# A change to a kernel

A Trainium2 kernel in Tile. Each change is traced through the code before it is run; then its result is given, and at the end why.

## The inputs

From the reference program:

~~~python
D_MODEL = 2048
BATCH = 1
SEQ = 256
DEPTH = 2
CHUNK = 64
Q_BLOCK = 128
N_MIXERS = 2
CONV_WIDTH = 31
N_HEADS = 16
QK_NOPE_DIM = 128
QK_ROPE_DIM = 64
V_HEAD_DIM = 128
Q_LORA_RANK = 512
KV_LORA_RANK = 512
D_FF = 4 * D_MODEL
ROPE_THETA = 10000.0
NORM_EPS = 1e-6
LN_EPS = 1e-5
N_CONV_LAYERS = (DEPTH + 1) // 2
N_MLA_LAYERS = DEPTH // 2
kernel_name = "hybrid_conformer_conv_mla_sqrelu_trunk"
_drawn_inputs = setup_inputs
def setup_inputs(seed: int = 0) -> dict:
    key = jax.random.key(seed)
    ks = iter(jax.random.split(key, 32))
    f32 = jnp.float32
    def dense(shape, fan_in):
        return jax.random.normal(next(ks), shape, f32) * (fan_in ** -0.5)
    def gain(shape):
        return 1.0 + 0.02 * jax.random.normal(next(ks), shape, f32)
    def bias(shape):
        return 0.02 * jax.random.normal(next(ks), shape, f32)
    Nc, Nm, D = N_CONV_LAYERS, N_MLA_LAYERS, D_MODEL
    x = jax.random.normal(next(ks), (BATCH, SEQ, D), f32)
    positions = jnp.broadcast_to(jnp.arange(SEQ, dtype=jnp.int32)[None, :], (BATCH, SEQ))
    return {
        "x": x,
        "positions": positions,
        "norm_mixer_g": gain((DEPTH, D)),
        "norm_mlp_g": gain((DEPTH, D)),
        "conv_w_pw1": dense((Nc, D, 2 * D), D),
        "conv_b_pw1": bias((Nc, 2 * D)),
        "conv_w_dw": dense((Nc, CONV_WIDTH, D), CONV_WIDTH),
        "conv_b_dw": bias((Nc, D)),
        "conv_ln_g": gain((Nc, D)),
        "conv_ln_b": bias((Nc, D)),
        "conv_w_pw2": dense((Nc, D, D), D),
        "conv_b_pw2": bias((Nc, D)),
        "mla_w_in": dense((Nm, D, Q_LORA_RANK + KV_LORA_RANK + QK_ROPE_DIM), D),
        "mla_q_norm_g": gain((Nm, Q_LORA_RANK)),
        "mla_kv_norm_g": gain((Nm, KV_LORA_RANK)),
        "mla_w_q_up": dense((Nm, Q_LORA_RANK, N_HEADS * (QK_NOPE_DIM + QK_ROPE_DIM)), Q_LORA_RANK),
        "mla_w_kv_up": dense((Nm, KV_LORA_RANK, N_HEADS * (QK_NOPE_DIM + V_HEAD_DIM)), KV_LORA_RANK),
        "mla_w_o": dense((Nm, N_HEADS * V_HEAD_DIM, D), N_HEADS * V_HEAD_DIM),
        "mlp_w1": dense((DEPTH, D, D_FF), D),
        "mlp_w2": dense((DEPTH, D_FF, D), D_FF),
        "final_norm_g": gain((D,)),
    }
def setup_inputs(seed=0):
    import zlib
    import numpy as np
    out = dict(_drawn_inputs(seed))
    spreads = {}
    factors = {'norm_mixer_g': 4.019,
     'conv_b_pw1': 4.105,
     'conv_ln_g': 3.94,
     'conv_ln_b': 4.626,
     'conv_b_pw2': 2.671,
     'mla_q_norm_g': 8.0,
     'mla_kv_norm_g': 8.0,
     'final_norm_g': 2.905}
    for name, (base, spread) in spreads.items():
        noise = np.random.default_rng([zlib.crc32(name.encode()), seed]).standard_normal(out[name].shape)
        drawn = base * np.exp(spread * noise) if base else spread * noise
        out[name] = __import__('jax').numpy.asarray(drawn.astype(out[name].dtype))
    for name, factor in factors.items():
        out[name] = (out[name] * factor).astype(out[name].dtype)
    return out
~~~

## The kernel

This version passes the check below. Parts that the changes do not touch are left out, as marked.

~~~python
import math
from contextlib import ExitStack
from fractions import Fraction
import concourse.bass as bass
import concourse.tile as tile
from concourse import mybir
from concourse._compat import with_exitstack
from concourse.masks import make_identity
F32 = mybir.dt.float32
F32R = mybir.dt.float32r
BF16 = mybir.dt.bfloat16
I32 = mybir.dt.int32
AF = mybir.ActivationFunctionType
ALU = mybir.AluOpType
AX = mybir.AxisListType
P = 128
D = 2048
KC = D // P
T = 2
S = T * P
FF = 4 * D
NB = 512
NNB = D // NB
W = 31
PAD = W - 1
H = 16
DN = 128
DR = 64
DV = 128
QR = 512
KR = 512
CHUNK = 64
HALVES = 2
PAD_CONST = 24
PAD_SMALL = 32
PAD_RIGHT = 48
PAD_KV = 8
PAD_O = 56
WB = 6
LOOK = WB // 2 - 1
LAST_PE = 22
SIDE = 2
LAST_SIDE = (3, 6, 4)
JOIN = 14
LEAD = 7
REST = (16, 18, 22)
LAST_REST = (20, 17, 0)
FILL_AT = (5, 15)
SEVENS = ((1, 3, 5, 7, 9, 11, 13),) * 3 + ((0, 2, 4, 6, 8, 10, 12),)
N_WARM = 14
N_WARM_LN = (8, 26, 14)
EPS = 1e-6
LN_EPS = 1e-5
SCALE = (DN + DR) ** -0.5
NEG = -1.0e30
TWO_PI = 2.0 * math.pi
def two_pi_parts(n, bits=6):
    rest = Fraction("6.283185307179586476925286766559005768394338798750")
    parts, lsb = [], Fraction(1, 8)
    for _ in range(n):
        q = (rest // lsb) * lsb
        parts.append(float(q))
        rest -= q
        lsb /= 1 << bits
    return parts
PI_PARTS = two_pi_parts(9)
@with_exitstack
def trunk_kernel(
    ctx: ExitStack,
    tc: tile.TileContext,
    x: bass.AP,
# ... lines 72 to 93 left out
):
    nc = tc.nc
    PSUM = bass.MemoryType.PSUM
    const = ctx.enter_context(tc.tile_pool(name="const", bufs=1))
    main = ctx.enter_context(tc.tile_pool(name="main", bufs=1))
    wpool = ctx.enter_context(tc.tile_pool(name="wpool", bufs=2))
    small = ctx.enter_context(tc.tile_pool(name="small", bufs=2))
    psum, psum_cx = {}, [ExitStack()]
    def repool(name, **banks):
        psum_cx[0].close()
        psum_cx[0] = ExitStack()
        psum.clear()
        for kind, n in banks.items():
            psum[kind] = psum_cx[0].enter_context(tc.tile_pool(name=kind + name, bufs=n, space=PSUM, reuse_waits="tile"))
    ctx.callback(lambda: psum_cx[0].close())
    const.tile([P, PAD_CONST], F32, name="pad_const")
    small.tile([P, PAD_SMALL], F32, tag="pad_small", name="pad_small", bufs=1)
    edge = ctx.enter_context(tc.tile_pool(name="edge", bufs=1, side="right"))
    pad_right = edge.tile([P, PAD_RIGHT], F32, name="pad_right")
    nc.gpsimd.memset(pad_right, 0.0)
    uid = [0]
    def nm(s):
        uid[0] += 1
        return f"{s}_{uid[0]}"
    def acc_tile():
        return psum["acc"].tile([P, NB], F32, tag="acc", name=nm("acc"))
    def tr_tile():
        return psum["tr"].tile([P, NB], F32, tag="tr", name=nm("tr")) if "tr" in psum else acc_tile()
    def load(srcs, nj):
        raw = wpool.tile([P, nj, sum(src.shape[-1] for src in srcs)], F32, tag="raw", name=nm("raw"), bufs=3)
        at = 0
        for src in srcs:
            nc.sync.dma_start(raw[:, :, at : at + src.shape[-1]], src)
            at += src.shape[-1]
        return raw
    def split_half(raw, h, eng):
        _, nj, cols = raw.shape
        js = slice(h * nj // 2, (h + 1) * nj // 2)
        hi = wpool.tile([P, nj // 2, cols], F32R, tag="hi", name=nm("hi"), bufs=WB)
        lo = wpool.tile([P, nj // 2, cols], F32R, tag="lo", name=nm("lo"), bufs=WB)
        nc.scalar.activation(hi, raw[:, js, :], AF.Copy)
        eng.tensor_tensor(lo, raw[:, js, :], hi.bitcast(F32), op=ALU.subtract)
        return hi, lo
    def split(raw, eng):
        half = raw.shape[1] // 2
        parts = [split_half(raw, h, eng) for h in range(2)]
        def at_j(j):
            hi, lo = parts[j // half]
            return hi[:, j % half, :], lo[:, j % half, :]
        return at_j
    def load_split(srcs, nj):
        return split(load(srcs, nj), nc.vector)
    def rows(w, k0, nk, c0, n):
        return w[k0 * P : (k0 + nk) * P, c0 : c0 + n].rearrange(
            "(j p) n -> p j n", p=P
        )
    def mm3(ps, sh, sl, mh, ml, start, stop):
        nc.tensor.matmul(ps, sh, mh, start=start, stop=False)
        nc.tensor.matmul(ps, sl, mh, start=False, stop=False)
        nc.tensor.matmul(ps, sh, ml, start=False, stop=stop)
    def hi_part(ps, hi, scale=1.0):
        nc.scalar.activation(hi, ps, AF.Copy, scale=scale)
    def lo_part(ps, hi, lo, scale=None):
        if scale is None:
            nc.vector.tensor_tensor(lo, ps, hi.bitcast(F32), op=ALU.subtract)
        else:
            nc.vector.scalar_tensor_tensor(
                out=lo, in0=ps, scalar=scale, in1=hi.bitcast(F32), op0=ALU.mult, op1=ALU.subtract
            )
    def rsqrt(ms, n, eps, name):
        v = small.tile([P, n], F32, tag=f"v{name}", name=nm("v"))
        y = small.tile([P, n], F32, tag=f"y{name}", name=nm("y"))
        t = small.tile([P, n], F32, tag=f"t{name}", name=nm("t"))
        nc.vector.tensor_scalar(v, ms, scalar1=eps, scalar2=None, op0=ALU.add)
        nc.scalar.activation(t, v, AF.Sqrt)
        nc.vector.reciprocal(y, t)
        nc.vector.scalar_tensor_tensor(out=t, in0=y, scalar=-0.5, in1=y, op0=ALU.mult, op1=ALU.mult)
        nc.vector.tensor_tensor(t, t, v, op=ALU.mult)
        nc.vector.scalar_tensor_tensor(out=y, in0=t, scalar=1.5, in1=y, op0=ALU.add, op1=ALU.mult)
        return y
    def warm(fn):
        w = small.tile([P, 1], F32, tag="warm", name=nm("warm"))
        nc.scalar.activation(w, ident[:, 0:1], fn)
    def keep_warm(src, n):
        pt = acc_tile()
        for i in range(n):
            nc.tensor.transpose(pt[:, i % 4 * P : (i % 4 + 1) * P], src, ident)
    def rms_rstd(ssq, n_parts, dim, name):
        ms = small.tile([P, T], F32, tag=f"ms{name}", name=nm("ms"))
        if n_parts > 1:
            nc.vector.tensor_reduce(ms, ssq, axis=AX.X, op=ALU.add)
            nc.vector.tensor_scalar(ms, ms, scalar1=1.0 / dim, scalar2=None, op0=ALU.mult)
        else:
            nc.vector.tensor_scalar(ms, ssq[:, :, 0], scalar1=1.0 / dim, scalar2=None, op0=ALU.mult)
        return rsqrt(ms, T, EPS, name)
    def to_T(src, k0, hi, lo, gain, pt=None):
# ... lines 190 to 197 left out
        ps = [pt[:, j * S : (j + 1) * S] for j in range(2)]
# ... lines 199 to 203 left out
    xs = main.tile([P, T, D], F32, name="xs")
# ... lines 205 to 212 left out
    ident = const.tile([P, P], F32, name="ident")
    make_identity(nc, ident)
    def stage_rows(pool, srcs, queue):
        stage = pool.tile([P, P], F32, tag="stage", name=nm("stage"), bufs=6)
        at = 0
        for v, r in srcs:
            queue.dma_start(stage[at : at + r, :], v.rearrange("a (c p) -> (a c) p", p=P))
            at += r
        return stage
    def turn(dst, stage):
        n = dst.shape[-1]
        pt = tr_tile()
        nc.tensor.transpose(pt[:, :n], stage[:n, :], ident[:n, :n])
        nc.vector.tensor_copy(dst, pt[:, :n])
    n_vecs, n_vecs2 = (sum(r for _, r in v) for v in (vec_rows, vec_rows2))
    vecs = const.tile([P, n_vecs], F32, name="vecs")
    vecs2 = const.tile([P, n_vecs2], F32, name="vecs2")
# ... lines 230 to 234 left out
    def right_pool(name, bufs):
        xt_cx[0].close()
        xt_cx[0] = ExitStack()
        return xt_cx[0].enter_context(tc.tile_pool(name=name, bufs=bufs, side="right", reuse_waits="tile"))
    ctx.callback(lambda: xt_cx[0].close())
    def open_xt(name):
        pool = right_pool(name, 1)
        xt[:] = [
            pool.tile([P, KC // NNB, 2 * S], F32R, name=nm("xt")) for _ in range(NNB)
        ]
# ... lines 245 to 248 left out
    scratch = main.tile([P, NB], F32, name="scratch")
    xh_kt = lambda k, t: xh(k)[:, t * P : (t + 1) * P]
    xl_kt = lambda k, t: xl(k)[:, t * P : (t + 1) * P]
    def residual_stage(last, gain, r_scale=None):
        ssq = small.tile([P, T, NNB], F32, tag="ssq", name=nm("ssq")) if last else None
        def add(n, ps, t):
            sl = slice(n * NB, (n + 1) * NB)
            if r_scale is None:
                nc.vector.tensor_tensor(xs[:, t, sl], ps[t], xs[:, t, sl], op=ALU.add)
            else:
                nc.vector.scalar_tensor_tensor(
                    out=xs[:, t, sl], in0=ps[t], scalar=r_scale[:, t : t + 1], in1=xs[:, t, sl],
                    op0=ALU.mult, op1=ALU.add,
                )
        def prepare(n, only=None):
            sl = slice(n * NB, (n + 1) * NB)
            if last:
                if gain is not None:
                    for j in range(2):
                        to_T(xs, 4 * n + 2 * j, xh, xl, gain)
                for t in range(T) if only is None else [only]:
                    nc.scalar.activation(scratch, xs[:, t, sl], AF.Square, accum_out=ssq[:, t, n : n + 1])
        return ssq, add, prepare
    def product_A(w, k_lo, nk, hi, lo, add, prepare, blocks=range(NNB), due=(), finish=None, before=None):
        due = list(due)
        for n in blocks:
# ... lines 275 to 277 left out
            def products(u, t):
                for j in range(4):
                    k = 4 * u + j
                    mm3(ps[t], hi(k, t), lo(k, t), *wjs[u](j), k == 0, k == nk - 1)
            for u in range(nk // 4):
                wjs.append(load_split([rows(w, k_lo + 4 * u, 4, n * NB, NB)], 4))
                if u < nk // 4 - n_end:
                    for j in range(4):
                        k = 4 * u + j
                        for t in range(T):
                            mm3(ps[t], hi(k, t), lo(k, t), *wjs[u](j), k == 0, k == nk - 1)
                while due:
                    prepare(due.pop(0))
                if u == 0 and n_end:
                    before()
# ... lines 293 to 299 left out
            else:
                for t in range(T):
                    add(n, ps, t)
                due.append(n)
        while due:
            prepare(due.pop(0))
    NPAIR = FF // P // HALVES // 2
    N_SEVEN = len(SEVENS[0])
    A11, A22, A12, S3, S1, S2, S4 = range(7)
    class Unit:
        def __init__(self, src, nj, chunks):
            self.src, self.nj, self.chunks = src, nj, chunks
    class Chunk:
        def __init__(self, prep, run, after=(), now=None, flush=False):
            self.prep, self.run, self.after, self.now, self.flush = prep, run, after, now, flush
    def hi_lo(n):
        return [wpool.tile([P, n, NB], F32R, tag=c, name=nm(c), bufs=WB) for c in ("hi", "lo")]
    def split_into(parts, src):
        nc.scalar.activation(parts[0], src, AF.Copy)
        nc.vector.tensor_tensor(parts[1], src, parts[0].bitcast(F32), op=ALU.subtract)
    def stream(units, todo):
        raws, parts, late = {}, {}, []
        def start(u):
            if u < len(units):
                raws[u] = load([units[u].src], units[u].nj)
        chunks = [(u, c) for u, unit in enumerate(units) for c in range(len(unit.chunks))]
        done = [0]
        def prep():
            n = done[0]
            if n == len(chunks):
                return
            done[0] += 1
            u, c = chunks[n]
            held = late[:]
            late.clear()
            if units[u].chunks[c].flush:
                while held:
                    held.pop(0)()
            more = units[u].chunks[c].prep(raws[u], parts.setdefault(u, {}))
            if more is not None:
                late.append(more)
            for fn in held:
                fn()
            if c == units[u].last_read:
                start(u + 3)
        for u in range(3):
            start(u)
        for n, (u, c) in enumerate(chunks):
            while done[0] < min(n + WB, len(chunks)):
                prep()
                if todo:
                    todo.pop(0)()
            if done[0] == len(chunks):
                while late:
                    late.pop(0)()
                for fn in todo[: 2 if n < len(chunks) - 1 else None]:
                    todo.remove(fn)
                    fn()
            chunk = units[u].chunks[c]
            chunk.run(parts[u])
            if chunk.now is not None:
                chunk.now()
            todo += chunk.after
        while todo:
            todo.pop(0)()
    def mlp(layer, ssq, next_gain, finish=None, before=None, last_w1=None):
        w1, w2 = mlp_w1[layer], mlp_w2[layer]
        units, nkh = [], FF // P // HALVES
        r2 = small.tile([P, T], F32, tag="r2", name=nm("r2"))
        made_stage, pre = [], []
        def up_unit(hs, c0, u, ps, after):
            def chunk(h):
                def prep(raw, parts):
                    parts[h] = hi_lo(2)
                    split_into(parts[h], raw[:, 2 * h : 2 * h + 2, :])
                def run(parts):
                    if not ps:
                        ps.extend(acc_tile() for _ in range(4))
                    wh, wl = parts.pop(h)
                    for j in range(2):
                        k = 4 * u + 2 * h + j
                        for b in range(4):
                            bs = slice(b * P, (b + 1) * P)
                            nc.tensor.matmul(ps[b], wh[:, j, bs], xhl(k), start=k == 0, stop=False)
                            nc.tensor.matmul(ps[b][:, :S], wl[:, j, bs], xh(k), start=False, stop=k == KC - 1)
                return Chunk(prep, run, after if h == 1 else [])
            unit = Unit(rows(w1, 4 * u, 4, c0, NB), 4, [chunk(h) for h in range(2)])
            unit.last_read = 1
            return unit
        def up_steps(mp, hs, sevens, p, ps, b2):
            held = {}
            def square():
                v = mp.tile([P, 2, S], F32, tag="v", name=nm("v"), bufs=2)
                for b in range(2):
                    nc.scalar.activation(v[:, b, :], ps[2 * b2 + b][:, S:], AF.Copy)
                for b in range(2):
                    nc.vector.tensor_tensor(v[:, b, :], ps[2 * b2 + b][:, :S], v[:, b, :], op=ALU.add)
                if p in sevens:
                    f = mp.tile([P, 8, P], F32, tag="W", name=nm("W"), bufs=1)
                    nc.vector.scalar_tensor_tensor(
                        out=f[:, 0:4, :].rearrange("p (b t) n -> p b (t n)", b=2), in0=v, scalar=0.0, in1=v,
                        op0=ALU.max, op1=ALU.mult,
                    )
                    nc.gpsimd.tensor_tensor(
                        f[:, 4:6, :], f[:, 0:1, :].broadcast_to([P, 2, P]), f[:, 1:3, :], op=ALU.subtract
                    )
                    nc.gpsimd.tensor_tensor(f[:, 6, :], f[:, 1, :], f[:, 5, :], op=ALU.subtract)
                    nc.gpsimd.tensor_tensor(f[:, 7, :], f[:, 3, :], f[:, 6, :], op=ALU.subtract)
                    held["src"], shape, tag, n = f[:, 1:8, :], [P, 7, P], "s", N_SEVEN
                else:
                    nc.vector.scalar_tensor_tensor(out=v, in0=v, scalar=0.0, in1=v, op0=ALU.max, op1=ALU.mult)
                    held["src"], shape, tag, n = v, [P, 2, S], "g", NPAIR - N_SEVEN
                held["hl"] = [mp.tile(shape, F32R, tag=tag + c, name=nm(tag + c), bufs=n) for c in "hl"]
            def part():
                hs[p] = held["hl"]
                split_into(hs[p], held["src"])
            return square, part
        def down_units(mp, hs, sevens, hf, n2):
            last_seven = max(sevens)
            last = hf == HALVES - 1
            if last and not made_stage:
                made_stage.append(residual_stage(True, next_gain, r2))
            nssq, _, prepare = made_stage[0] if last else (None, None, None)
            na, nb = 2 * n2, 2 * n2 + 1
            banks, seen = {}, set()
            outs = {(1, nb): "P2", (1, na): "Q3", (0, nb): "P4", (0, na): "Q0"}
            tail = last and n2 == NNB // 2 - 1 and finish is not None
            kept = []
            def xs_add(n, src, t):
                sl = slice(n * NB, (n + 1) * NB)
                nc.vector.scalar_tensor_tensor(
                    out=xs[:, t, sl], in0=src, scalar=r2[:, t : t + 1], in1=xs[:, t, sl], op0=ALU.mult, op1=ALU.add
                )
            def mm(name, sh, sl, mh, ml, stop):
                if name not in banks:
                    banks[name] = acc_tile()
                mm3(banks[name], sh, sl, mh, ml, name not in seen, stop)
                seen.add(name)
            def plain(p, k, part, n, t):
                gh, gl = (a[:, k, t * P : (t + 1) * P] for a in hs[p])
                bs = n - na
                mm(outs[t, n], gh, gl, part[0][:, bs, :], part[1][:, bs, :], p == NPAIR - 1 and k == 1)
            def early():
                s1, s5 = (mp.tile([P, NB], F32, tag="v", name=nm("v"), bufs=2) for _ in range(2))
                uv = mp.tile([P, 2, NB], F32, tag="W", name=nm("W"), bufs=1)
                u, v = uv[:, 0, :], uv[:, 1, :]
                def first():
                    nc.scalar.activation(s1, banks["P1"], AF.Copy)
                    nc.scalar.activation(s5, banks["Q5"], AF.Copy)
                    nc.vector.tensor_tensor(u, s1, banks["Q6"], op=ALU.subtract)
                    nc.vector.tensor_tensor(v, u, banks["Q7"], op=ALU.subtract)
                def second():
                    xs_add(nb, s1, 1)
                    xs_add(nb, v, 0)
                    nc.gpsimd.tensor_tensor(u, s5, u, op=ALU.subtract)
                    nc.gpsimd.tensor_tensor(v, s5, v, op=ALU.subtract)
                def third():
                    xs_add(na, u, 1)
                    xs_add(na, v, 0)
                return [first, second, third]
            def end():
                for t, n in ((0, nb), (1, nb), (1, na), (0, na)):
                    xs_add(n, banks[outs[t, n]], t)
                if last:
                    pre.extend((prepare, n) for n in (na, nb))
            def finale():
                before(nssq)
                for t in range(T):
                    for n in (nb, na):
                        for p, parts in kept:
                            for k in range(2):
                                plain(p, k, parts[k], n, t)
                        xs_add(n, banks[outs[t, n]], t)
                        prepare(n, t)
                    finish(nssq, t)
            def next_prepare():
                if pre:
                    fn, n = pre.pop(0)
                    fn(n)
            def plain_unit(p):
                def chunk(k):
                    def prep(raw, parts):
                        parts[k] = hi_lo(2)
                        split_into(parts[k], raw[:, k, :].rearrange("p (b n) -> p b n", b=2))
                    def run(parts):
                        if tail and p > last_seven:
                            if k == 0:
                                kept.append((p, parts))
                            if p == NPAIR - 1 and k == 1:
                                finale()
                            return
                        for t in range(T):
                            for n in (na, nb):
                                plain(p, k, parts[k], n, t)
                    after = []
                    if p == NPAIR - 2 and last and n2 == NNB // 2 - 1:
                        after = [next_prepare]
                    if k == 1 and p == NPAIR - 1 and not tail:
                        return Chunk(prep, run, now=end)
                    return Chunk(prep, run, after)
                return [chunk(k) for k in range(2)], 1
            def seven_unit(p):
                x, tt = [], []
                gh_gl = lambda f: (a[:, f, :] for a in hs[p])
                def run(names):
                    def fn(parts):
                        for name, f, key, i in names:
                            part = parts[key]
                            mm(name, *gh_gl(f), part[0][:, i, :], part[1][:, i, :],
                               p == last_seven and name in ("P1", "Q5", "Q6", "Q7"))
                    return fn
                def one(raw, parts):
                    x.append(raw.rearrange("p j (b n) -> p (j b) n", b=2))
                    tt.append(mp.tile([P, 2, NB], F32, tag="T", name=nm("T"), bufs=1))
                    parts["one"] = hi_lo(1)
                    nc.vector.tensor_tensor(
                        tt[0], x[0][:, 0:1, :].broadcast_to([P, 2, NB]), x[0][:, 1:3, :], op=ALU.add
                    )
                    split_into(parts["one"], x[0][:, 1:2, :])
                def two(raw, parts):
                    parts["two"] = hi_lo(2)
                    split_into(parts["two"], x[0][:, 2:4, :])
                def t13(raw, parts):
                    parts["t13"] = hi_lo(2)
                    split_into(parts["t13"], tt[0])
                    for i in range(2):
                        nc.vector.tensor_tensor(tt[0][:, i, :], tt[0][:, 0, :], x[0][:, 2 + i, :], op=ALU.add)
                def t24(raw, parts):
                    parts["t24"] = hi_lo(2)
                    return lambda: split_into(parts["t24"], tt[0])
                return [
                    Chunk(one, run([("P1", A11, "one", 0)]), flush=True),
                    Chunk(two, run([("Q3", S4, "two", 0), ("P2", A12, "two", 1)])),
                    Chunk(t13, run([("Q5", S1, "t13", 0), ("Q7", S3, "t13", 1)])),
                    Chunk(
                        t24, run([("Q6", S2, "t24", 0), ("P4", A22, "t24", 1)]),
                        now=todo_early if p == last_seven else None,
                    ),
                ], 2
            def todo_early():
                first, *others = early()
                first()
                todo[:0] = others
            made = []
            for p in range(NPAIR):
                chunks, last_read = seven_unit(p) if p in sevens else plain_unit(p)
                unit = Unit(rows(w2, hf * nkh + 2 * p, 2, na * NB, 2 * NB), 2, chunks)
                unit.last_read = last_read
                made.append(unit)
            return made
        with ExitStack() as cx:
            mp = cx.enter_context(tc.tile_pool(name=f"mp{layer}", bufs=1, reuse_waits="tile"))
            todo = []
            def norm():
                r = rms_rstd(ssq, NNB, D, "n")
                nc.vector.tensor_tensor(r2, r, r, op=ALU.mult)
            for hf in range(HALVES):
                hs, sevens = {}, SEVENS[2 * layer + hf]
                for g in range(nkh // 4):
                    ps = []
                    for u in range(KC // 4):
                        after = []
                        if u == KC // 4 - 1:
                            (sa, pa), (sb, pb) = (up_steps(mp, hs, sevens, 2 * g + b2, ps, b2) for b2 in range(2))
                            after = [sa, sb, pa, pb]
                            if g == nkh // 4 - 1 and hf == 0:
                                after.append(norm)
                            if g == nkh // 4 - 1 and hf == HALVES - 1 and last_w1 is not None:
                                after.append(last_w1)
                        units.append(up_unit(hs, (hf * nkh + 4 * g) * P, u, ps, after))
                for n2 in range(NNB // 2):
                    units += down_units(mp, hs, sevens, hf, n2)
            with tc.manual_schedule():
                stream(units, todo)
            return made_stage[0][0], [lambda fn=fn, n=n: fn(n) for fn, n in pre]
    with ExitStack() as cx:
        cv = cx.enter_context(tc.tile_pool(name="cv", bufs=1, reuse_waits="tile"))
        cv2 = cx.enter_context(tc.tile_pool(name="cv2", bufs=2, reuse_waits="tile"))
# ... lines 578 to 581 left out
        NW = W * KC // 4
        w_dw = cv.tile([P, W * KC], F32, name="w_dw")
        vecs_rows = stage_rows(cv, vec_rows, nc.scalar)
        xn = cv.tile([P, T, D], F32, tag="tok", name="xn")
        b2 = cv.tile([P, D], F32, name="b2")
        cn = cv.tile([P, T, D], F32, tag="tok", name="cn")
        sh = cv.tile([P, KC, S], F32R, name="sh")
        sl_ = cv.tile([P, KC, S], F32R, name="sl_")
        stats = cv.tile([P, T, KC // 2, 6], F32, name="stats")
        UC = 2
        NU = UC * KC
        raws, wjs = {}, {}
        def conv_load(n):
            if n < NU:
                c, k = n // UC, n % UC * 8
                raws[n] = load(
                    [rows(conv_w_pw1[0], k, 8, c * P, P), rows(conv_w_pw1[0], k, 8, D + c * P, P)], 8
                )
            elif n < NU + KC // 2:
                raws[n] = load([rows(conv_w_pw2[0], 2 * (n - NU), 2, 0, 2 * NB)], 2)
        def conv_half(n, h):
            if n < NU + KC // 2:
                wjs[n, h] = split_half(raws[n], h, nc.gpsimd if 0 < n + h and (n, h) < (NU + 1, 1) else nc.vector)
        def conv_split(n):
            conv_half(n, 0)
            conv_half(n, 1)
        def conv_w(n, j):
            half = raws[n].shape[1] // 2
            hi, lo = wjs[n, j // half]
            return hi[:, j % half, :], lo[:, j % half, :]
        def conv_mm(c, k0, nk=4):
            for k in range(k0, k0 + nk):
                wh, wl = conv_w(UC * c + k // 8, k % 8)
                for b in range(2):
                    bs = slice(b * P, (b + 1) * P)
                    o = pss[c][b][:, :S]
                    nc.tensor.matmul(o, wh[:, bs], xh(k), start=k == 0, stop=False)
                    nc.tensor.matmul(o, wh[:, bs], xl(k), start=False, stop=False)
                    nc.tensor.matmul(o, wl[:, bs], xh(k), start=False, stop=k == KC - 1)
# ... lines 621 to 624 left out
        def sum_tile():
            return psum["sum"].tile([P, NB], F32, tag="sum", name=nm("sum"))
        def ca_part(c):
            if c // 2 not in cas:
                cas[c // 2] = cv2.tile([P, 2 * S], F32, tag="ca", name=nm("ca"))
            return cas[c // 2][:, c % 2 * S : (c % 2 + 1) * S]
        def glu(c):
            ub = ubs[c] = cv2.tile([P, PAD + S], F32, tag="ub", name=nm("ub"), bufs=3)
            (nc.vector if c == KC - 1 else nc.gpsimd).memset(ub[:, 0:PAD], 0.0)
            sg = cv2.tile([P, S], F32, tag="sg", name=nm("sg"), bufs=1)
# ... lines 635 to 640 left out
            else:
                vb = cv2.tile([P, S], F32, tag="vb", name=nm("vb"), bufs=1)
                nc.scalar.activation(vb, va[:, :S], AF.Identity, bias=b_pw1[:, c : c + 1])
                nc.gpsimd.tensor_tensor(ub[:, PAD:], vb, sg, op=ALU.mult)
        def product(c, w):
            pr = cv2.tile([P, S], F32, tag="tp", name=nm("tp"), bufs=sum(LAST_SIDE))
            nc.scalar.activation(pr, ubs[c][:, w : w + S], AF.Copy, scale=tap(c, w))
            return pr
        def diag(c, w):
            dg = cv2.tile([P, P], F32, tag="dg", name=nm("dg"), bufs=LAST_PE)
            nc.scalar.activation(dg, ident, AF.Copy, scale=tap(c, w))
            return dg
        dgs, last_sum, turns = [], [], {}
        def last_products(w0, w1):
            for w in range(w0, w1):
                nc.tensor.matmul(
                    last_sum[0], dgs[w], ubs[KC - 1][:, w : w + S], start=w == 0, stop=w == LAST_PE - 1
                )
# ... lines 659 to 676 left out
        def side_sum(c):
            ps = sides[c]
            step = 1
            while step < len(ps):
                for i in range(0, len(ps) - step, 2 * step):
                    nc.gpsimd.tensor_tensor(ps[i], ps[i], ps[i + step], op=ALU.add)
                step *= 2
        def dve_tap(c):
# ... lines 685 to 695 left out
            if not left[c]:
                if c == KC - 1:
                    half = cv2.tile([P, S], F32, tag="half", name=nm("half"), bufs=1)
# ... lines 699 to 729 left out
        def to_tokens(c):
            if c % 2 == 0:
                cts[c // 2] = acc_tile() if c == KC - 2 else tr_tile()
            ct = cts[c // 2]
            for t in range(T):
                q = 2 * t + c % 2
                nc.tensor.transpose(
                    ct[:, q * P : (q + 1) * P], ca_part(c)[:, t * P : (t + 1) * P], ident
                )
        def ln_stats(c):
            fill = []
            if c % 2 == 1:
                ct = cts[c // 2]
                for t in range(T):
                    fill.append(
                        lambda t=t: nc.vector.bn_stats(stats[:, t, c // 2, :], ct[:, t * S : (t + 1) * S])
                    )
                fill.append(lambda: nc.scalar.activation(
                    cn[:, :, (c - 1) * P : (c + 1) * P], ct.rearrange("p (t n) -> p t n", t=T), AF.Copy
                ))
            return fill
# ... lines 751 to 753 left out
        for i in range(4):
            w_rows.append(cv.tile([P, P], F32, tag="stage", name=nm("stage"), bufs=6))
# ... lines 756 to 760 left out
        with tc.manual_schedule():
            warm(AF.Sqrt)
            xst = cv.tile([P, NNB, 6], F32, name="xst")
            xsq = cv.tile([P, 2], F32, name="xsq")
            xmv = cv.tile([P, 2], F32, name="xmv")
            ms0 = cv.tile([P, T], F32, name="ms0")
# ... lines 767 to 780 left out
            def norm0(n):
                for t in range(T):
                    nc.vector.tensor_scalar(
                        xn[:, t, n * NB : (n + 1) * NB], xs[:, t, n * NB : (n + 1) * NB],
                        scalar1=r0[:, t : t + 1], scalar2=None, op0=ALU.mult,
                    )
            def turn0(n):
                for j in range(2):
                    pt = acc_tile() if n == 2 else sum_tile() if n == 1 or j == 1 else None
                    to_T(xn, 4 * n + 2 * j, xh, xl, g_mix[0], pt)
# ... lines 791 to 854 left out
            mv = small.tile([P, T, 2], F32, tag="mv", name=nm("mv"))
# ... lines 856 to 861 left out
            def ln_norm(jj):
                ks = slice(2 * jj * P, (2 * jj + 2) * P)
                for t in range(T):
                    nc.vector.tensor_scalar(
                        cn[:, t, ks], cn[:, t, ks], scalar1=mv[:, t, 0:1], scalar2=rl[:, t : t + 1],
                        op0=ALU.subtract, op1=ALU.mult,
                    )
# ... lines 869 to 888 left out
            NP = KC // 2
# ... lines 890 to 918 left out
    HR = DR // 2
    with tc.tile_pool(name="rt", bufs=1, reuse_waits="tile") as rt:
        pos_i = rt.tile([P, T], I32, name="pos_i")
        nc.scalar.dma_start(pos_i, positions[0].rearrange("(t p) -> p t", p=P))
        pos = rt.tile([P, T], F32, name="pos")
        nc.vector.tensor_copy(pos, pos_i)
        fr = rt.tile([P, HR], F32, name="fr")
        nc.scalar.dma_start(fr, inv_freq[0:1, :].partition_broadcast(P))
        an = rt.tile([P, T, HR], F32, name="an")
        for t in range(T):
            nc.vector.tensor_scalar(an[:, t, :], fr, scalar1=pos[:, t : t + 1], scalar2=None, op0=ALU.mult)
        MAGIC = 1.5 * 2.0**23
        BIG = 2048.0
        k1 = rt.tile([P, T, HR], F32, name="k1")
        k2 = rt.tile([P, T, HR], F32, name="k2")
        an2 = rt.tile([P, T, HR], F32, name="an2")
        def turns(dst, src, unit):
            nc.vector.tensor_scalar(
                dst, src, scalar1=1.0 / (TWO_PI * unit), scalar2=MAGIC, op0=ALU.mult, op1=ALU.add
            )
            nc.vector.tensor_scalar(dst, dst, scalar1=MAGIC, scalar2=unit, op0=ALU.subtract, op1=ALU.mult)
        def off(dst, src, k, i):
            nc.vector.scalar_tensor_tensor(
                out=dst, in0=k, scalar=-PI_PARTS[i], in1=src, op0=ALU.mult, op1=ALU.add
            )
# ... lines 944 to 963 left out
        sin = const.tile([P, T, HR], F32, name="sin")
        cos = const.tile([P, T, HR], F32, name="cos")
# ... lines 966 to 970 left out
    with ExitStack() as cx:
        at = cx.enter_context(tc.tile_pool(name="at", bufs=1, reuse_waits="tile"))
        at2 = cx.enter_context(tc.tile_pool(name="at2", bufs=2, reuse_waits="tile"))
        def rope(dst, src, t, nh, eng):
            a, b = src[:, :, 0:HR], src[:, :, HR:DR]
            cb = cos[:, t : t + 1, :].broadcast_to([P, nh, HR])
            sb = sin[:, t : t + 1, :].broadcast_to([P, nh, HR])
            m = [at2.tile([P, 4, HR], F32, tag=f"m{i}", name=nm("m"), bufs=1)[:, :nh, :] for i in range(4)]
            eng.tensor_tensor(m[0], a, cb, op=ALU.mult)
            eng.tensor_tensor(m[1], b, sb, op=ALU.mult)
            eng.tensor_tensor(m[2], b, cb, op=ALU.mult)
            eng.tensor_tensor(m[3], a, sb, op=ALU.mult)
            eng.tensor_tensor(dst[:, :, 0:HR], m[0], m[1], op=ALU.subtract)
            eng.tensor_tensor(dst[:, :, HR:DR], m[2], m[3], op=ALU.add)
        HG = 4
        NG = H // HG
        DQ = DN + DR
        NKV = (KR + DR) // 2
        NJ = 4
        wq4 = mla_w_q_up[0].rearrange("(j p) (h n) -> p j h n", p=P, n=DQ)
        units, pieces = [], {}
        def unit(key, srcs, shape):
            pieces[key] = len(units)
            units.append((srcs, shape))
# ... lines 995 to 998 left out
        def kv_unit(g, i):
            unit(("kvu", g, i), [rows(mla_w_kv_up[0], 0, NJ, (g * HG + 2 * i) * (DN + DV), 2 * (DN + DV))],
                 [P, NJ, 2 * (DN + DV)])
        def q_units(g):
            hs = slice(g * HG, (g + 1) * HG)
            qn = ("qn", g), [wq4[:, j : j + 1, hs, :DN] for j in range(NJ)], [P, NJ, HG * DN]
            qp = ("qp", g), [wq4[:, j : j + 1, hs, DN:] for j in range(NJ)], [P, NJ, HG * DR]
            for u in (qn, qp) if g == 1 else (qp, qn):
                unit(*u)
# ... lines 1008 to 1019 left out
        def u_load(n):
            if n < len(units):
                srcs, shape = units[n]
                raw = raws[n] = wpool.tile(shape, F32, tag="raw", name=nm("raw"), bufs=3)
                for i, src in enumerate(srcs):
                    dst = raw if len(srcs) == 1 else raw[:, i : i + 1, :]
                    if len(src.shape) == 4:
                        dst = dst.rearrange("p j (h n) -> p j h n", h=src.shape[2])
                    nc.sync.dma_start(dst, src)
        def u_split(n, h):
            if n < len(units):
                parts[n, h] = split_half(raws[n], h, nc.vector)
        def w_at(key, j):
            n = pieces[key]
            half = units[n][1][1] // 2
            hi, lo = parts[n, j // half]
            return hi[:, j % half, :], lo[:, j % half, :]
        def start_unit(key, h):
            n = pieces[key]
            pending.append((n + LOOK, h))
        pending = []
        def prefetch(n=9):
            while pending and n > 0:
                n -= 1
                u, h = pending.pop(0)
                u_split(u, h)
                if h == 1:
                    u_load(u + 3)
        pad_kv = at.tile([P, PAD_KV], F32, name="pad_kv")
        nc.gpsimd.memset(pad_kv, 0.0)
        kvh = at.tile([P, KR // P, S], F32R, name="kvh")
        kvl = at.tile([P, KR // P, S], F32R, name="kvl")
        qh = at.tile([P, QR // P, S], F32R, name="qh")
        ql = at.tile([P, QR // P, S], F32R, name="ql")
        kpA = at.tile([P, S], F32R, name="kpA")
        kpB = at.tile([P, S], F32R, name="kpB")
        qpB = [at.tile([P, HG, S], F32R, name=f"qpB{i}") for i in range(2)]
# ... lines 1057 to 1067 left out
        pad_o = at.tile([P, PAD_O], F32, name="pad_o")
        nc.gpsimd.memset(pad_o, 0.0)
        oh = at.tile([P, H, S], F32R, name="oh")
        ol = at.tile([P, H, S], F32R, name="ol")
        kvh_k, kvl_k, qh_k, ql_k = (lambda k, a=a: a[:, k, :] for a in (kvh, kvl, qh, ql))
        def squares(src, dim):
            sq = small.tile([P, T, 1], F32, tag="sq", name=nm("sq"))
            for t in range(T):
                nc.scalar.activation(scratch, src[:, t, :dim], AF.Square, accum_out=sq[:, t, :])
            return sq
        def normed(src, dim, sq):
            rr = rms_rstd(sq, 1, dim, "m")
            for t in range(T):
                nc.vector.tensor_scalar(
                    src[:, t, :dim], src[:, t, :dim], scalar1=rr[:, t : t + 1], scalar2=None, op0=ALU.mult
                )
        gp = []
        kTs, vvs, qTs, qps, qpAs = {}, {}, {}, {}, {}
        def parts_tile(tag):
            return [gp[0].tile([P, HG, S], F32R, tag=tag + c, name=nm(tag + c)) for c in "hl"]
        def in_parts(o, parts, i):
            hi_part(o, parts[0][:, i, :])
            lo_part(o, parts[0][:, i, :], parts[1][:, i, :])
        def kv_piece(g, i, c):
            key = ("kvu", g, i)
            if i == 0 and c == 0:
                kTs[g] = parts_tile("kT")
                vvs[g] = gp[0].tile([P, T, HG * DV], F32, tag="vv", name=nm("vv"))
# ... lines 1096 to 1129 left out
        def qp_piece(g, t):
# ... lines 1131 to 1139 left out
            qp = at2.tile([P, HG, DR], F32, tag="qp", name=nm("qp"))
            rope(qp, qr, t, HG, nc.gpsimd)
            hl = qps[g, t] = at2.tile([P, HG, 2, DR], F32R, tag="qhl", name=nm("qhl"))
            later.append([4 if g == 0 else 3, lambda: qp_parts(qp, hl)])
        later = []
        def piece(work):
            due = list(later)
            work()
            for e in due:
                e[0] -= 1
                if e[0] == 0:
                    later.remove(e)
                    e[1]()
        def qp_parts(qp, hl):
            hi_part(qp, hl[:, :, 0, :])
            nc.gpsimd.tensor_tensor(hl[:, :, 1, :], qp, hl[:, :, 0, :].bitcast(F32), op=ALU.subtract)
        def qp_turn(g, m):
# ... lines 1157 to 1164 left out
            if m == 0:
                qpAs[g] = gp[0].tile([P, HG, S], F32R, tag="qpA", name=nm("qpA"))
# ... lines 1167 to 1170 left out
        def kv_work(g):
            return [lambda i=i, c=c: kv_piece(g, i, c) for i in range(HG // 2) for c in range(4)]
        def q_work(g):
            qn = [lambda i=i: qn_piece(g, i) for i in range(HG)]
            qp = [lambda t=t: qp_piece(g, t) for t in range(T)]
            return qn + qp if g == 1 else qp + qn
        def group_work(g):
            kv = kv_work(g)
            return q_work(g) + kv
        sides = [(0, 0, P), (1, P, S)]
        scs, prs, zss, pTs = {}, {}, {}, {}
        def scores(h):
            g, i = divmod(h, HG)
            ss = scs[h] = acc_tile()
            mx = at2.tile([P, T], F32, tag="mx", name=nm("mx"))
            zs = zss[h] = at2.tile([P, T], F32, tag="zs", name=nm("zs"))
            pr = prs[h] = at2.tile([P, 3 * P], F32, tag="pr", name=nm("pr"))
# ... lines 1188 to 1202 left out
        def weights(h):
            pr, zs = prs[h], zss.pop(h)
            nc.vector.reciprocal(zs, zs)
            for t, at_, n in sides:
                q = pr[:, at_ : at_ + n]
                nc.vector.tensor_scalar(q, q, scalar1=zs[:, t : t + 1], scalar2=None, op0=ALU.mult)
        def weights_turn(h):
            pr = prs.pop(h)
            pt = tr_tile()
            for b in range(3):
                nc.tensor.transpose(pt[:, b * P : (b + 1) * P], pr[:, b * P : (b + 1) * P], ident)
            pT = pTs[h] = gp[0].tile([P, 3 * P], F32, tag="pT", name=nm("pT"))
            nc.scalar.activation(pT, pt[:, : 3 * P], AF.Copy)
        def values(h):
            g, i = divmod(h, HG)
            pT = pTs.pop(h)
            vs = slice(i * DV, (i + 1) * DV)
            o = acc_tile()[:, :S]
            nc.tensor.matmul(o, vvs[g][:, 0, vs], pT[:, :S], start=True, stop=False)
            nc.tensor.matmul(o[:, P:], vvs[g][:, 1, vs], pT[:, S:], start=False, stop=True)
            hi_part(o, oh[:, h, :])
            lo_part(o, oh[:, h, :], ol[:, h, :])
# ... lines 1225 to 1227 left out
        def o_piece(k):
            m, j = divmod(k, 2)
            if k == 0:
                ps_o.extend([[acc_tile() for _ in range(T)] for _ in range(2)])
            start_unit(("o", m), j)
            wh, wl = w_at(("o", m), j)
            for b in range(2):
                bs = slice(b * NB, (b + 1) * NB)
                for t in range(T):
                    mm3(ps_o[b][t], oh_kt(k, t), ol_kt(k, t), wh[:, bs], wl[:, bs], k == 0, k == H - 1)
        with tc.manual_schedule():
# ... lines 1239 to 1244 left out
            ckv = at.tile([P, T, KR + DR], F32, tag="cx", name="ckv")
# ... lines 1246 to 1265 left out
            for k in range(KC):
# ... lines 1267 to 1275 left out
                if k == 3:
                    normed(ckv, KR, sq)
                    kps = []
                    for t in range(T):
                        kp = at2.tile([P, 1, DR], F32, tag="kp", name=nm("kp"), bufs=1)
                        rope(kp, ckv[:, t : t + 1, KR:], t, 1, nc.vector)
                        hhl = at2.tile([P, 3, DR], F32R, tag="hhl", name=nm("hhl"))
# ... lines 1283 to 1297 left out
            cq = at.tile([P, T, QR], F32, tag="cx", name="cq")
# ... lines 1299 to 1365 left out
    def load_gain():
        fp = right_pool("fin", 1)
        fin["g"] = gf = fp.tile([P, D], F32, name="gf")
        nc.scalar.dma_start(gf, final_norm_g.rearrange("(a n) -> a n", a=1).partition_broadcast(P))
    def gained(t, n):
        sl = slice(n * NB, (n + 1) * NB)
        nc.vector.tensor_tensor(xs[:, t, sl], xs[:, t, sl], fin["g"][:, sl], op=ALU.mult)
    def finish(ssq, t):
        v = small.tile([P, 1], F32, tag="msf", name=nm("ms"))
        w = small.tile([P, 1], F32, tag="wsf", name=nm("ws"))
        y = small.tile([P, 1], F32, tag="ysf", name=nm("ys"))
        q = small.tile([P, 1], F32, tag="qsf", name=nm("qs"))
# ... lines 1378 to 1398 left out
    def before(ssq):
        for t in range(T):
            m = small.tile([P, 1], F32, tag="msp", name=nm("msp"))
            nc.vector.tensor_reduce(m, ssq[:, t, : NNB // 2], axis=AX.X, op=ALU.add)
            nc.vector.tensor_scalar(m, m, scalar1=1.0 / D, scalar2=EPS, op0=ALU.mult, op1=ALU.add)
            part.append(m)
            for n in range(NNB // 2):
                gained(t, n)
    mlp(1, ssq, None, finish, before, load_gain)
_INS = [
# ... lines 1409 to 1412 left out
def kernel(**inputs):
# ... lines 1414 to 1420 left out
    for name, a in given.items():
        arrays[f"in_{name}"] = a
        args.append(nc.dram_tensor(f"in_{name}", a.shape, mybir.dt.from_np(a.dtype), kind="ExternalInput").ap())
    args.append(nc.dram_tensor("out_0", (1, S, D), F32, kind="ExternalOutput").ap())
# ... lines 1425 to 1429 left out
~~~

## The check

Each version is built for the chip and then run in the instruction-level simulator with its race detector on. The run must end, and the outputs must be finite and agree with the reference within bounds. A version can fail by a data race, a semaphore race, a deadlock, NaN or inf, wrong values, a read of memory that it has not written, or a refusal by the build. The simulator fills memory that was never written with NaN and refuses most reads of bytes that still belong to an earlier tile. Tile gives a tile its slot at its first write; tiles of one tag take their slots in the order in which the code first writes them, while other ready work may be reordered; a deadlock over slots is found when the kernel is built.

## Change 1, to the kernel above

~~~diff
--- before.py
+++ after.py
@@ -46,7 +46,7 @@
 REST = (16, 18, 22)
 LAST_REST = (20, 17, 0)
 FILL_AT = (5, 15)
-SEVENS = ((1, 3, 5, 7, 9, 11, 13),) * 3 + ((0, 2, 4, 6, 8, 10, 12),)
+SEVENS = (tuple(range(0, 16, 2)),) * 4
 N_WARM = 14
 N_WARM_LN = (8, 26, 14)
 EPS = 1e-6
@@ -346,9 +346,9 @@
             start(u)
         for n, (u, c) in enumerate(chunks):
             while done[0] < min(n + WB, len(chunks)):
-                prep()
                 if todo:
                     todo.pop(0)()
+                prep()
             if done[0] == len(chunks):
                 while late:
                     late.pop(0)()
@@ -510,7 +510,7 @@
                     return fn
                 def one(raw, parts):
                     x.append(raw.rearrange("p j (b n) -> p (j b) n", b=2))
-                    tt.append(mp.tile([P, 2, NB], F32, tag="T", name=nm("T"), bufs=1))
+                    tt.append(mp.tile([P, 2, NB], F32, tag="W", name=nm("T"), bufs=1))
                     parts["one"] = hi_lo(1)
                     nc.vector.tensor_tensor(
                         tt[0], x[0][:, 0:1, :].broadcast_to([P, 2, NB]), x[0][:, 1:3, :], op=ALU.add
~~~

### Trace

1. The diff, in order.
 - `SEVENS` becomes the even pairs 0 to 14 for all four halves. This sets `N_SEVEN`, the bufs of tags `s*` and `g*`, and the chunk sequence.
 - In `stream`, `todo.pop(0)()` now runs before `prep()` in each trip.
 - In `one`, the `tt` tile moves from tag "T" to tag "W" of pool `mp`, bufs=1. "W" already serves `f` in `square` and `uv` in `early`.

2. Counts. NPAIR = 8192/128/2/2 = 16, so pairs run 0 to 15. `N_SEVEN` is 8, and the plain tags get 16-8 = 8. Per half there are 8 even and 8 odd pairs, so each tag has one slot per live pair.

3. Space. One more "s" pair costs 2 x 7 x 128 x 4 = 7168 bytes, and one less "g" pair frees 2 x 512 x 4 = 4096. Tag "T" frees 2 x 512 x 4 = 4096. "W" stays at 8 x 128 x 4 = 4096, equal to the tt tile. The net is -1024 bytes, so space closes.

4. Are the coefficients still right with pair 0 and pair 14 as sevens? `last_seven = max(sevens)` is 14, and pair 15 is plain and stops P2, Q3, P4 and Q0. P1, Q5, Q6 and Q7 stop at 14. `mm` takes its start flag from `seen`, so a seven as first pair starts each bank it meets. Q0 first starts at pair 1. This closes.

5. The swapped pop. Chunk n runs after preps through n+5, with or without the swap. For an up group, `after = [sa, sb, pa, pb]` is appended after its last run, and then one entry is popped per trip. The swap moves each entry ahead of that trip's prep. `sa` still precedes `pa`, and `hs[p]` is filled in `part` before its use as long as the down run comes later. Let L be the last up chunk of a half: pair 14's `pa` falls in trip L+3, well before pair 14's down chunk. This closes by itself.

6. Now tag "W", one slot, under `tc.manual_schedule()`, whose work is emitted in the order that `stream` calls it. With pair 0 a seven, the down chunks after L are: L+1 `one`, L+2 `two`, L+3 `t13`, L+4 `t24`, L+5 and L+6 the plain pair 1, L+7 `one` of pair 2.
 First question: does pair 0's T collide with `f`? Group 6's entries run in trips L-7 to L-4, with `pa` (the reader of pair 12's `f`) at L-5. Pair 0's `one` is prepped at L-4, after it. Its last reader is the lambda returned by `t24`, prepped at L-1 and run from `held` at trip L. Group 7's `sa` comes at L+1. That handover closes.

7. Second question: what comes next in "W"? Group 7 covers pairs 14 and 15, and 14 is in `sevens`.
 - Trip L+1: `sa` runs and writes `f` into W; `held["src"]` is `f[:, 1:8, :]`. Then prep L+6.
 - Trip L+2: `sb` (pair 15, plain) runs, then prep L+7, which is `one` of pair 2. It makes a new W tile and writes it with `nc.vector.tensor_tensor(tt[0], ...)`.
 - Trip L+3: `pa` runs `split_into(hs[p], held["src"])`, which reads `f` on ScalarE and on VectorE.
 So the new tile's first write stands before the last reads of the old one. The slot can pass on only when `f` is released, after `pa`'s `nc.vector.tensor_tensor(parts[1], src, ...)`. That instruction is behind the waiting write on VectorE, whose queue the Trainium skill calls strict FIFO. The write waits for a read that cannot start until the write is done. With "T" separate, the two lifetimes overlapped harmlessly in different slots.

8. Would the old pop order avoid it? With prep first, trip L+2 still preps L+7 before trip L+3's `pa`; the cycle does not depend on the swap.

9. The same at `early`. At pair 14's `t24` run (chunk m, n2=0), the next column block's `one` is m+3 and was prepped in trip m-2. `first()` writes `uv` in W during trip m, while that T is still read by `t24`'s late split in trip m+2. A second cycle stands there.

10. Wrong data or a stale read would need the slot to pass early. The release follows all accessors, so the wait stays unsatisfied instead. The first failure met is the cycle of step 7, in layer 0's first half, certain in the fixed emission order and due to be reported as a slot deadlock when the kernel is built. Step 9 is second. The forecast is a deadlock.

Verdict before the run: it deadlocks (chance of passing: 3 in 100).

### Result

The version deadlocked.

~~~text
DeadlockException: Deadlock detected!
Tile T_744_5480 (needed by I-5483, InstTensorTensor from kernel.py::515) is waiting for a slot of tag 'W' of pool 'mp0' (bufs=1); all of that tag's slots are held by W_734_5455.
Tile raw_755_5516 (needed by I-5517, InstDMACopy from kernel.py::126) is waiting for a slot of tag 'raw' of pool 'wpool' (bufs=3); all of that tag's slots are held by raw_720_5324, raw_728_5392, raw_739_5466.
If the tiles on a line above must be live at the same time, raise bufs= for their tag or give some of them another tag.
  line 1425, in kernel: with tile.TileContext(nc) as tc:
~~~

## Trying a fix

Step 7 found the named cycle: `T_744_5480` needs tag 'W' of pool 'mp0' (bufs=1) at kernel.py::515, while `W_734_5455`, pair 14's `f`, holds it until `pa`. The raw line follows from that stall. Step 9's cycle is printed code's second. A return to tag "T" would make step 3's net +3072 bytes, and the printed tiles alone nearly fill 224 KiB, so one shared slot is kept. This repair runs `pa` before the pop-first trip's `one`, and takes `uv` out of W: `scratch` plus the two "v" slots hold what `early` needs once `s1` is consumed first. The same change of `SEVENS` leaves no plain pair 14, so `next_prepare` is never queued and `before` would read unwritten `ssq`; this repair queues it behind `early`, which frees four banks.

~~~diff
--- before.py
+++ after.py
@@ -442,13 +442,12 @@
             def early():
                 s1, s5 = (mp.tile([P, NB], F32, tag="v", name=nm("v"), bufs=2) for _ in range(2))
-                uv = mp.tile([P, 2, NB], F32, tag="W", name=nm("W"), bufs=1)
-                u, v = uv[:, 0, :], uv[:, 1, :]
+                u, v = scratch, s1
                 def first():
                     nc.scalar.activation(s1, banks["P1"], AF.Copy)
                     nc.scalar.activation(s5, banks["Q5"], AF.Copy)
                     nc.vector.tensor_tensor(u, s1, banks["Q6"], op=ALU.subtract)
+                    xs_add(nb, s1, 1)
                     nc.vector.tensor_tensor(v, u, banks["Q7"], op=ALU.subtract)
                 def second():
-                    xs_add(nb, s1, 1)
                     xs_add(nb, v, 0)
                     nc.gpsimd.tensor_tensor(u, s5, u, op=ALU.subtract)
@@ -492,10 +491,7 @@
                             for n in (na, nb):
                                 plain(p, k, parts[k], n, t)
-                    after = []
-                    if p == NPAIR - 2 and last and n2 == NNB // 2 - 1:
-                        after = [next_prepare]
                     if k == 1 and p == NPAIR - 1 and not tail:
                         return Chunk(prep, run, now=end)
-                    return Chunk(prep, run, after)
+                    return Chunk(prep, run)
                 return [chunk(k) for k in range(2)], 1
             def seven_unit(p):
@@ -540,5 +536,5 @@
                 first, *others = early()
                 first()
-                todo[:0] = others
+                todo[:0] = others + ([next_prepare] * 2 if last and n2 == NNB // 2 - 1 else [])
             made = []
             for p in range(NPAIR):
@@ -562,5 +558,5 @@
                         if u == KC // 4 - 1:
                             (sa, pa), (sb, pb) = (up_steps(mp, hs, sevens, 2 * g + b2, ps, b2) for b2 in range(2))
-                            after = [sa, sb, pa, pb]
+                            after = [sa, pa, sb, pb]
                             if g == nkh // 4 - 1 and hf == 0:
                                 after.append(norm)
~~~

At the seam `sa` comes in trip L+1 and `pa` in L+2 before that trip's prep, so `f` is read before the next T is written. `early` no longer touches W. In the last block `second` and `third` run in trip len-2, both prepares in trip len-1, before `finale`. The space total stays at -1024 bytes. Risks are the PSUM banks, since `sb` now comes at L+3, just before that run needs a fifth bank, and left-out users of `scratch` or the hidden `to_T` lines. Chance of passing: 84 in 100.

The patched version passed the check.

The run confirms the patch as a whole; no hunk was tested alone, and the patched version was not run on a chip. It cures the order and keeps the new `SEVENS`, the pop order and T in "W". `sb` comes one trip later, and `v` now waits until `s1` is added. That tag "T" would not fit is a guess about left-out tiles. By the printed code, both calls of `next_prepare` could also hang on pair 15's first chunk; that was not run.

## Why change 1 failed

The rule, from the message and the code: a bufs=1 slot passes on only when the old tile's last accessor is done, and here that accessor was emitted after the newcomer's first write.

In the starting kernel T had its own tag, and pairs 14 and 15 were both plain, so group 7 made no `f` at all.

On a chip. The build stops while the instructions are being ordered, so no program exists and nothing reaches a chip.

The trace in hindsight. Step 7 decided it: its trips L+1, L+2 and L+3 recount correctly. Its last sentence does not hold for the starting kernel, whose `SEVENS` ended at 13 or 12, so group 7 had no `f` to overlap with T. Step 8 holds: the swapped pop is not the cause. The -1024 bytes of step 3 recount too.

Step 9's second cycle stands in the code but was never run alone: `uv` in trip m, T's late split in trip m+2. The patched version lacks it, with `u` in `scratch` and `v` in `s1`.

Step 4 left one thing out: `next_prepare` hung only on a plain pair `NPAIR - 2`. With 14 a seven in the last half, layer 1's `before` would read `ssq` columns never written. No run showed this; the patched version queues both prepares behind `early`.

To carry over. When a tile moves to a one-slot tag that other steps use, in work emitted in a fixed order as under `tc.manual_schedule()`, write out the trip in which each holder's last read is emitted and check that it precedes the newcomer's first write. Deferred callbacks such as `pa` count at their pop, not where they are defined.
